# A change to a kernel

A Trainium2 kernel in raw Bass. Each change is traced through the code before it is run; then its result is given, and at the end why.

## The inputs

From the reference program:

~~~python
D_MODEL = 2048
BATCH = 1
SEQ = 256
DEPTH = 2
DEC_BATCH = 8
DEC_SEQ = 1
PAST_LEN = 1024
PAGE_SIZE = 128
CONV_CH = 1024
CONV_WIDTH = 31
CONV_STATE = CONV_WIDTH - 1
MLA_HEADS = 8
QK_NOPE = 128
QK_ROPE = 64
V_DIM = 128
MLA_WIDTH = MLA_HEADS * V_DIM
Q_LORA = 512
KV_LORA = 256
MLA_SCALE = (QK_NOPE + QK_ROPE) ** -0.5
ROPE_BASE = 10000.0
Q_BLOCK = 128
MIX_WIDTH = CONV_CH + MLA_WIDTH
IN_SPLITS = (CONV_CH, CONV_CH, CONV_CH, Q_LORA, KV_LORA, QK_ROPE, MLA_WIDTH)
IN_COLS = 3 * CONV_CH + Q_LORA + KV_LORA + QK_ROPE + MLA_WIDTH
N_MEM = 256
MEM_HEADS = 4
MEM_HEAD_DIM = 128
MEM_WIDTH = MEM_HEADS * MEM_HEAD_DIM
MEM_SCALE = MEM_HEAD_DIM ** -0.5
EPS = 1e-6
kernel_name = "hymba_conformer_mla_memxattn_step"
~~~

The reference program's inputs, by name, type and shape:

~~~text
x_prompt: float32 [1, 256, 2048]
x_sample: float32 [8, 1, 2048]
mem_prompt: float32 [1, 256, 2048]
cache_kv_latent: float32 [80, 2, 128, 256]
cache_k_rope: float32 [80, 2, 128, 64]
state_conv: float32 [8, 2, 30, 1024]
cache_mem_k: float32 [8, 2, 256, 4, 128]
cache_mem_v: float32 [8, 2, 256, 4, 128]
page_table: int32 [8, 8]
norm_mix_pre: float32 [2, 2048]
w_in: float32 [2, 2048, 4928]
conv_w: float32 [2, 31, 1024]
conv_b: float32 [2, 1024]
conv_ln_g: float32 [2, 1024]
conv_ln_b: float32 [2, 1024]
q_norm_g: float32 [2, 512]
w_uq: float32 [2, 512, 8, 192]
kv_norm_g: float32 [2, 256]
w_uk: float32 [2, 256, 8, 128]
w_uv: float32 [2, 256, 8, 128]
w_out: float32 [2, 2048, 2048]
norm_mix_post: float32 [2, 2048]
norm_x_pre: float32 [2, 2048]
norm_mem: float32 [2, 2048]
w_xq: float32 [2, 2048, 4, 128]
w_mk: float32 [2, 2048, 4, 128]
w_mv: float32 [2, 2048, 4, 128]
w_xo: float32 [2, 4, 128, 2048]
norm_x_post: float32 [2, 2048]
~~~

## The kernel

This version passes the check below. Parts that the changes do not touch are left out, as marked.

~~~python
import numpy as np
import concourse.bass as bass
from concourse import mybir
F32 = mybir.dt.float32
F32R = mybir.dt.float32r
I32 = mybir.dt.int32
ALU = mybir.AluOpType
ACT = mybir.ActivationFunctionType
AX = mybir.AxisListType.X
ds = bass.ds
P = 128
D = 2048
KC = D // P
# ... lines 14 to 16 left out
L = 2
# ... lines 18 to 25 left out
NM, MH, MD = 256, 4, 128
# ... lines 27 to 34 left out
G_MIX, G_POST, G_XPRE, G_MEM, G_XPOST, C_B, LN_G, LN_B, G_Q, G_KV = 0, 16, 32, 48, 64, 80, 88, 96, 104, 108
NPAR = 110
NU = 72
NG = 84
U_KPE, U_HEAD, U_MK, U_OUT, U_MV, U_XQ, U_XO = 6, 8, 40, 44, 60, 64, 68
NST = 2
# ... lines 41 to 43 left out
        self.sem, self.n, self.first = nc.alloc_semaphore(name), n, first
    def at(self, l, k):
        return l * self.n + (k + self.first)
class Chain:
    def __init__(self, nc, eng, name, n):
        self.eng, self.sem, self.n, self.k, self.l = eng, nc.alloc_semaphore(name), n, 0, 0
# ... lines 50 to 53 left out
    def wait(self, k=None):
# ... lines 55 to 60 left out
def build(nc, A, O):
# ... lines 62 to 67 left out
    ident = sb("ident", [P, P])
    ones = sb("ones", [P, P])
    fold = sb("fold", [P, P])
    epsv = sb("epsv", [P, 1])
# ... lines 72 to 76 left out
    parall = sb("parall", [P, L, NPAR])
# ... lines 78 to 94 left out
    sm = sb("sm", [P, 16])
# ... lines 96 to 98 left out
    def at(name, shape, off, dt=F32):
        n = int(np.prod(shape[1:])) * 4
        assert BASE + off + n <= nc.sbuf_usable_end, (name, BASE + off + n - nc.sbuf_usable_end)
        return nc.alloc_sbuf_tensor_at(name, shape, dt, offset=BASE + off)
    A0, A1, B0, B1, W = 0, ABYTES, 2 * ABYTES, 3 * ABYTES, 4 * ABYTES
    M = W + 42016
    HALF = ABYTES // 2
    Ahi = at("Ahi", [P, KC, T], A0, F32R)
    Alo = at("Alo", [P, KC, T], A1, F32R)
# ... lines 108 to 110 left out
    xsN = at("xsN", [NB, D], B1)
    memN = [at(f"memN{t}", [P, D], M + 4 * D * t) for t in range(2)]
# ... lines 113 to 115 left out
    prow = at("prow", [NPAR, L, P], B1 + 8192)
# ... lines 117 to 161 left out
    yg = at("yg", [P, KC, T], W)
# ... lines 163 to 170 left out
    R = 96 + NB
# ... lines 172 to 180 left out
    dX = at("dX", [R, NM], W + 8192)
    doX = at("doX", [R, MD], W + 9216)
# ... lines 183 to 186 left out
    U = [bank("U0"), bank("U1")]
    ST = bank("ST")
    HAB = nc.alloc_psum_tensor("HAB", [P, 1024], F32)
    HA, HB = HAB[:, 0:512], HAB[:, 512:1024]
    HC, HD, HE = (bank(n) for n in ("HC", "HD", "HE"))
    allbanks = [U[0], U[1], ST, HA, HB, HC, HD, HE]
    def S(name):
        return nc.alloc_semaphore(name)
    credited = []
    def C(name, n, first=1, natural=False):
        c = Count(nc, name, n, first)
        if not natural:
            credited.append(c)
        return c
    stage_full = [S(f"stage_full{s}") for s in range(NST)]
    split_hi = C("split_hi", NU, NST)
    split_lo = C("split_lo", NU, NST)
    unit_done = C("unit_done", NU, 2)
    u_evac = C("u_evac", NG, 2)
# ... lines 206 to 212 stand in the diff
    sq_rdy = C("sq_rdy", 8, -4, natural=True)
    stat = C("stat", 8, 0, natural=True)
    std = C("std", 7, 0, natural=True)
    rsq = C("rsq", 7, -1, natural=True)
    hf_rdy = C("hf_rdy", 4)
    h_hi = C("h_hi", 12, 0, natural=True)
# ... lines 219 to 224 left out
    ctx_load, wuvD_load, wu_load = S("ctx_load"), S("wuvD_load"), S("wu_load")
# ... lines 226 to 235 left out
    cp_load = [[S(f"cp_load{hf}_{e}") for e in range(3)] for hf in range(2)]
    kt_mm, kt_act, kt_dve = C("kt_mm", 5 * NCH), C("kt_act", 3 * NCH), C("kt_dve", 2 * NCH)
    ds_mm, dm_rdy, dex, dpT_mm, dpT_ev, do_mm, do_ev = (
        C(n, NCH) for n in ("ds_mm", "dm_rdy", "dex", "dpT_mm", "dpT_ev", "do_mm", "do_ev"))
# ... lines 240 to 246 left out
    mn_hi, mn_lo = C("mn_hi", KC), C("mn_lo", KC)
    mn_mm = C("mn_mm", 8)
    mt_mm, mt_ev = C("mt_mm", 8), C("mt_ev", 8)
    km_load = [S(f"km_load{e}") for e in range(4)]
    vm_load = S("vm_load")
    m_zero = C("m_zero", 1)
# ... lines 253 to 260 stand in the diff
    st_mk = [S("st_mk0"), S("st_mk1")]
    passed = S("passed")
    def wait_apart(eng, sem, value):
        eng.wait_ge(sem, value)
        eng.sem_inc(passed, 1)
    def bc(ap, shape):
        return ap.to_broadcast(shape)
    w_in = A["w_in"].rearrange("l (k p) n -> p (l k) n", p=P)
    w_out = A["w_out"].rearrange("l (k p) n -> p (l k) n", p=P)
    w_xq = A["w_xq"].rearrange("l (k p) h e -> p (l k) (h e)", p=P)
    w_mk = A["w_mk"].rearrange("l (k p) h e -> p (l k) (h e)", p=P)
    w_mv = A["w_mv"].rearrange("l (k p) h e -> p (l k) (h e)", p=P)
    w_xo = A["w_xo"].rearrange("l h e d -> e (l h) d")
    w_uq = A["w_uq"].rearrange("l (k p) h e -> p (l k) (h e)", p=P)
    w_uk = A["w_uk"].rearrange("l (k p) h e -> p (l k) (h e)", p=P)
    w_uv = A["w_uv"].rearrange("l (k p) h e -> p (l k) (h e)", p=P)
    lat_d = A["cache_kv_latent"].rearrange("g l t r -> t (g l) r")
    kr_d = A["cache_k_rope"].rearrange("g l t r -> t (g l) r")
    mk_d = A["cache_mem_k"].rearrange("b l (t p) h e -> p (b l t) (h e)", p=P)
    mv_d = A["cache_mem_v"].rearrange("b l (t p) h e -> p (b l t) (h e)", p=P)
# ... lines 281 to 288 left out
    state_d = A["state_conv"].rearrange("b l s c -> b (l s) c")
    state_s = A["state_conv"].rearrange("b l s c -> s (b l) c")
# ... lines 291 to 315 left out
    def turn_bank(i):
        return (HA, HB, HC, HD, HE)[i % 5]
    def y_bank(b):
        return (HA, HB) if b in (4, 6) else U
    def kt_bank(n, k):
        return (HA, HB)[(5 * n + k) % 2]
# ... lines 322 to 324 left out
    head_units += [(COL_G, H - 1), (COL_GM, H - 1)]
    block = nc.Block()
    ctx = block.__enter__()
    @block.sync
    def _(sp):
# ... lines 330 to 343 stand in the diff
            sp.wait_ge(split_hi.sem, split_hi.at(l, u - NST + 1))
            sp.wait_ge(split_lo.sem, split_lo.at(l, u - NST + 1))
            sp.dma_start(dst, src).then_inc(stage_full[s], 16)
        def block_of(s, n=P):
            return stage[:, s, 0:KC * n].rearrange("p (k n) -> p k n", n=n)
        for l in range(L):
            for j in range(6):
# ... lines 351 to 364 stand in the diff
                load(l, U_MK + j, j % NST, block_of(j % NST), w_mk[:, ds(l * KC, KC), P * j:P * (j + 1)])
            def load_out(j):
                load(l, U_OUT + j, j % NST, block_of(j % NST), w_out[:, ds(l * KC, KC), j * P:(j + 1) * P])
            load_mk(0)
            load_mk(1)
            load_pages(sp, l, 0, 0)
            load_pages(sp, l, 1, 0)
            load_mk(2)
            load_pages(sp, l, 2, 0)
            load_pages(sp, l, 3, 0)
            load_mk(3)
            load_pages(sp, l, 4, 0)
            load_pages(sp, l, 5, 0)
            load_out(0)
            load_pages(sp, l, 6, 0)
            load_out(1)
            load_pages(sp, l, 7, 0)
            load_out(2)
            load_out(3)
            sp.dma_start(O["convs"][:, l, 0:CS - 1, :], A["state_conv"][:, l, 1:CS, :]).then_inc(st_shift, 16)
            with sp.Fori(0, 3) as i:
                for j in range(4):
                    load(l, U_OUT + 4 + j + i * 4, j % NST, block_of(j % NST),
                         w_out[:, ds(l * KC, KC), ds(i * 512 + (512 + j * P), P)])
            for j in range(4):
                load(l, U_MV + j, j % NST, block_of(j % NST), w_mv[:, ds(l * KC, KC), P * j:P * (j + 1)])
            for j in range(4):
                load(l, U_XQ + j, j % NST, block_of(j % NST), w_xq[:, ds(l * KC, KC), P * j:P * (j + 1)])
            for j in range(4):
                load(l, U_XO + j, j % NST, stage[:, j % NST, :].rearrange("p (k n) -> p k n", n=512),
                     w_xo[:, ds(l * MH, MH), 512 * j:512 * (j + 1)])
        y_d = O["yp"].rearrange("a (t p) d -> p (a t) d", p=P)
        for i in range(8):
            q, t = i // 2, i % 2
            sp.wait_ge(fin_dve, 9 + i + (2 if i >= 2 else 0))
            sp.dma_start(y_d[:, t, 512 * q:512 * q + 512], yR[t][:, 512 * q:512 * q + 512]).then_inc(st_y, 16)
        sp.wait_ge(fin_act, 4)
        sp.dma_start(O["ys"].rearrange("b s d -> (b s) d"), ysN[:, :]).then_inc(st_y, 16)
        sp.wait_ge(st_y, 16 * 9)
        sp.wait_ge(st_shift, 16 * L)
    @block.gpsimd
    def _(pool):
        pool.wait_ge(setup_done, 1)
        for b in range(NB):
            q, j = b // 4, b % 4
            pool.dma_start(dmask[32 * j:32 * j + NB, q * NB:(q + 1) * NB],
# ... lines 411 to 423 stand in the diff
                               state_s[:, ds(l + L * b, 1), :].rearrange("s a c -> s (a c)")).then_inc(ctx_load, 16)
            def load_up(i, done):
                wait_apart(pool, kv_mm.sem, kv_mm.at(l, done))
                for e in range(2):
                    col = i * 2 * (DN + DR) + e * (DN + DR)
# ... lines 429 to 435 left out
            wait_apart(pool, unit_done.sem, unit_done.at(l, 4))
# ... lines 437 to 439 left out
            for i in range(3):
                if l and i < 2:
                    wait_apart(pool, unit_done.sem, unit_done.at(l, U_HEAD + 2 + 2 * i))
                    pool.dma_start(memN[i][:, :], A["mem_prompt"].rearrange("a (t p) d -> p (a t) d", p=P)[:, i, :]
# ... lines 444 to 477 left out
            wait_apart(pool, unit_done.sem, unit_done.at(l, U_XQ))
# ... lines 479 to 496 left out
    def _(pe):
        mm, tr = nc.tensor.matmul, nc.tensor.transpose
        pe.wait_ge(ident_load, 16)
        pe.wait_ge(setup_done, 1)
        def x_columns(t, q, bk):
            for c in range(4):
                k = 4 * q + c
                last = tr(bk[:, c * P:(c + 1) * P], xN[:, t, k * P:(k + 1) * P], ident[:, :])
            last.then_inc(pro_mm, 1)
        pe.wait_ge(x_load[0], 16)
        x_columns(0, 0, U[0])
        x_columns(1, 0, U[1])
        pe.wait_ge(mem_load, 16)
# ... lines 510 to 538 stand in the diff
                for c in range(CC):
                    o = (l * CC + c) * CW
                    last = tr(U[1][:, o:o + CW], cwN[l][:, c * P:(c + 1) * P], ident[0:CW, 0:CW])
            last.then_inc(taps_mm, 1)
        for l in range(L):
            def unit(u, n, hi, lo, ready=None):
                s = n % 2
                bk = U[s]
# ... lines 547 to 549 left out
                for k in range(KC):
                    if ready is not None and k % 4 == 0:
                        ready(k // 4)
                    w = slice(k * P, (k + 1) * P)
                    mm(bk[:, 0:cols], whi[:, s, w], hi[:, k, :], start=(k == 0), stop=False)
                    mm(bk[:, 0:cols], whi[:, s, w], lo[:, k, :], start=False, stop=False)
                    last = mm(bk[:, 0:cols], wlo[:, s, w], hi[:, k, :], start=False, stop=(k == KC - 1))
                last.then_inc(unit_done.sem, 1)
            def part(u, n, hi, lo, k0, k1, bk=None):
                s = n % 2
                bk = U[s] if bk is None else bk
                if k0 == 0:
                    pe.wait_ge(split_lo.sem, split_lo.at(l, u + 1))
                    if bk is U[s]:
                        pe.wait_ge(u_evac.sem, u_evac.at(l, u - 1))
                for k in range(k0, k1):
                    w = slice(k * P, (k + 1) * P)
# ... lines 567 to 569 left out
                    last = mm(o, wlo[:, s, w], hi[:, k, :], start=False, stop=(k == KC - 1))
                if k1 == KC:
                    last.then_inc(unit_done.sem, 1)
            def sums(n, tiles, prev, waits):
                pe.wait_ge(std.sem, std.at(l, prev))
                for k, x in enumerate(tiles):
                    waits(k)
                    last = mm(ST[:, 0:T], ones[:, :], x, start=(k == 0), stop=(k == len(tiles) - 1))
                last.then_inc(stat.sem, 1)
            def group(tiles, first, last_):
                for j, x in enumerate(tiles):
                    last = mm(ST[32 * j:32 * j + 32, 0:T], ones[:, 0:32], x, start=first, stop=last_)
                return last
            def combine(n, r):
                pe.wait_ge(part_ev.sem, part_ev.at(l, r))
                mm(ST[:, 0:T], ones[:, :], sqs[:, :], start=True, stop=True).then_inc(stat.sem, 1)
            Ah, Al = Ahi[:, :, :], Alo[:, :, :]
# ... lines 587 to 589 left out
            else:
# ... lines 591 to 599 left out
                part(1, 1, Ah, Al, 8, KC)
# ... lines 601 to 605 left out
            part(3, 3, Ah, Al, 8 if l == 0 else 0, KC)
# ... lines 607 to 613 left out
            def rope_keys(j):
# ... lines 615 to 619 left out
                last.then_inc(unit_done.sem, 1)
# ... lines 621 to 638 left out
            mm(HE[:, 0:T], fold[:, :], tg[:, :], start=True, stop=True).then_inc(kvt_mm.sem, 1)
# ... lines 640 to 691 left out
            def head_values(h):
                pe.wait_ge(pT_ev.sem, pT_ev.at(l, h + 1))
                mm(HC[:, 0:TP], kvS[:, TP:TP + P], pTS[:, 0:TP], start=True, stop=False)
                mm(HC[:, P:TP], kvS[:, TP + P:TP + 2 * P], pTS[:, TP:TP + P], start=False, stop=True).then_inc(att_mm.sem, 1)
# ... lines 696 to 819 left out
            tr(HD[0:NB, 384:384 + DR], kpeT[0:DR, TP:T], ident[0:DR, 0:DR]).then_inc(kvt_mm.sem, 1)
# ... lines 821 to 965 left out
            def x_values(h):
# ... lines 967 to 969 left out
                for m in range(2):
                    last = mm(HE[:, 0:TP], mvN[:, m, h, :], pX[h % 2][:, m, :], start=(m == 0), stop=(m == 1))
                last.then_inc(xv_mm.sem, 1)
            XB = (Bhi[:, :, :], Blo[:, :, :])
            def y_keys(b):
# ... lines 975 to 983 left out
                for h in range(MH):
                    for t in range(2):
                        last = tr(y_bank(b)[h // 2][:, (h % 2) * NM + t * P:(h % 2) * NM + (t + 1) * P],
                                  Kt[b][:, t, h * MD:(h + 1) * MD], ident[:, :])
                last.then_inc(kT_mm.sem, 1)
            def y_scores(b):
                pe.wait_ge(kT_act.sem, kT_act.at(l, b + 1))
                pe.wait_ge(kT_dve.sem, kT_dve.at(l, b + 1))
                if b == 0:
                    pe.wait_ge(qm_rdy.sem, qm_rdy.at(l, 1))
                    pe.wait_ge(std.sem, std.at(l, 6))
                for h in range(MH):
                    last = mm(ST[32 * h:32 * h + NB, 0:NM], qm[:, h, b, :], KTs[b % 2][:, h, :],
# ... lines 997 to 1000 left out
            part(U_XQ + 1, 1, *XB, 4, KC)
            pe.wait_ge(mt_ev.sem, mt_ev.at(l, 7))
            part(U_XQ + 2, 2, *XB, 0, 8, bk=HC)
            x_scores(0)
            part(U_XQ + 2, 2, *XB, 8, KC, bk=HC)
# ... lines 1006 to 1008 left out
            part(U_XQ + 3, 3, *XB, 8, KC)
# ... lines 1010 to 1030 left out
            wait_apart(pe, yex.sem, yex.at(l, 1))
            for t in range(2):
                last = tr(HC[:, t * P:t * P + R], dX[:, t * P:(t + 1) * P], ident[0:R, 0:R])
            last.then_inc(ypT_mm.sem, 1)
            pe.wait_ge(ypT_ev.sem, ypT_ev.at(l, 1))
            pe.wait_ge(vm_load, l * (16 * NB) + 16 * NB)
            for b in range(NB):
                for t in range(2):
                    for h in range(MH):
                        last = mm(U[0][32 * h:32 * h + NB, 0:MD], pm[:, t, h, b, :], Vt[b][:, t, h * MD:(h + 1) * MD],
# ... lines 1041 to 1047 stand in the diff
                    pe.wait_ge(fin_dve, i - 4)
                for c in range(4):
                    last = tr(turn_bank(i)[:, c * P:(c + 1) * P], xT[:, 4 * q + c, t * P:(t + 1) * P], ident[:, :])
                last.then_inc(fin_mm, 1)
            pe.wait_ge(xo_lo.sem, xo_lo.at(l, 1))
            for j in range(4):
                pe.wait_ge(split_lo.sem, split_lo.at(l, U_XO + j + 1))
                for q in range(4):
                    bl = 4 * j + q
                    pe.wait_ge(u_evac.sem, u_evac.at(l, U_XO + bl - 1))
                    for k in range(MH):
                        w = slice(k * 512 + q * P, k * 512 + (q + 1) * P)
                        o = U[bl % 2][:, 0:T]
# ... lines 1061 to 1063 left out
                    last.then_inc(unit_done.sem if q == 3 else xo_mm.sem, 1)
# ... lines 1065 to 1068 left out
        def y_turn(i):
# ... lines 1070 to 1075 left out
            bk = (HA, HB, HC, HD, HE, U[0], U[1], HA)[i]
            for c in range(4):
                last = tr(bk[:, c * P:(c + 1) * P], yg[:, 4 * q + c, t * P:(t + 1) * P], ident[:, :])
# ... lines 1079 to 1084 left out
        for t in range(2):
            mm(ST[:, t:t + 1], ssq[:, t * P:(t + 1) * P], ones[:, 0:1], start=True, stop=False)
            mm(ST[:, t:t + 1], sqt[:, 3, t * P:(t + 1) * P], ones[:, 0:1], start=False, stop=True)
        mm(ST[:, 2:2 + NB], ones[:, :], ssq[:, TP:T], start=True, stop=False)
        mm(ST[:, 2:2 + NB], ones[:, :], sqt[:, 3, TP:T], start=False, stop=True).then_inc(stat.sem, 1)
# ... lines 1090 to 1093 left out
        for q in range(4):
            if q:
                pe.wait_ge(fin_dve, (10, 13, 14)[q - 1])
            for c in range(4):
                last = tr((ST, HB, HC, HD)[q][0:NB, c * P:(c + 1) * P], xT[:, 4 * q + c, TP:T], ident[:, :])
            last.then_inc(fin_mm, 1)
    @block.scalar
    def _(act):
        A_ = nc.scalar.activation
        def copy(out, in_, scale=1.0):
            return A_(out, in_, ACT.Copy, scale=scale)
        def x_rows(t):
            return xT[:, :, t * P:(t + 1) * P]
        def bank_rows(bk):
            return bk[:, :].rearrange("p (k n) -> p k n", n=P)
# ... lines 1109 to 1119 stand in the diff
                    act.wait_ge(x_load[q], 16)
            else:
                act.wait_ge(mem_load, 16)
            if t:
                act.wait_ge(row_sq, t)
            src, r = (xN[:, t, :], P) if t < 2 else (xsN[:, :], NB)
            A_(junk[0:r, :], src, ACT.Square, accum_out=rowq[0:r, t:t + 1]).then_inc(row_sq, 1)
        def root(stat_k, l, n, scale):
            act.wait_ge(stat.sem, stat_k)
            act.wait_ge(rsq.sem, n)
            A_(stdS[:, :], ST[:, 0:T], ACT.Sqrt, scale=scale, bias=epsv[:, 0:1]).then_inc(std.sem, 1)
        def scaled_root(l, r, scale):
            act.wait_ge(sv_rdy.sem, sv_rdy.at(l, r))
            A_(stdS[:, :], stdS[:, :], ACT.Sqrt, scale=scale, bias=epsv[:, 0:1]).then_inc(std.sem, 1)
        def partial(l, r):
            act.wait_ge(part_mm.sem, part_mm.at(l, r))
            act.wait_ge(stat.sem, stat.at(l, (0, 2, 3, 4, 6)[r - 1]))
            copy(sqs[:, :], ST[:, 0:T]).then_inc(part_ev.sem, 1)
        for l in range(L):
            def hi(u, par2, part=None, half=None, ll=l):
                s = par2 % 2
                if half != 1:
                    act.wait_ge(stage_full[s], ll * (16 * NU // NST) + (u * (16 // NST) + (16 - s * (16 // NST))))
                    act.wait_ge(unit_done.sem, unit_done.at(ll, u - 1))
                if half is not None:
                    w = slice(half * D // 2, (half + 1) * D // 2)
# ... lines 1146 to 1154 left out
            def step(u, n):
                act.wait_ge(unit_done.sem, unit_done.at(l, u + 1))
# ... lines 1157 to 1160 left out
                ins.then_inc(h_hi.sem, 1)
            def normed_upper(q):
                act.wait_ge(hf_rdy.sem, hf_rdy.at(l, q + 1))
                act.wait_ge(unit_done.sem, unit_done.at(l, U_KPE + q // 2 + 1))
                copy(Ahi[:, 4 * q:4 * q + 4, :], HFX[q // 2][:, 4 * (q % 2):4 * (q % 2) + 4, :]).then_inc(h_hi.sem, 1)
            par = parall[:, l, :]
# ... lines 1167 to 1184 stand in the diff
                    raw_upper(0, q, Ahi, G_MIX, par)
                    A_(yg[:, 4 * q:4 * q + 4, :], xT[:, 4 * q:4 * q + 4, :], ACT.Square).then_inc(sq_rdy.sem, 1)
                    if q == 1:
                        hi(1, 1)
            for j in range(6):
                step(j, j)
                if j + 2 < 6:
                    hi(j + 2, j)
                else:
# ... lines 1194 to 1203 stand in the diff
                if l == 0 and j == 1:
                    act.wait_ge(stat.sem, stat.at(0, 1))
                    copy(rsx[:, :], ST[:, 0:T]).then_inc(std.sem, 1)
                if l and j == 0:
                    partial(l, 1)
                    root(stat.at(l, 1), l, rsq.at(l, 0), 1.0 / (32 * D))
                if j == 2:
                    scaled_root(l, 1, 1.0 / KVL)
                if j == 4:
                    act.wait_ge(kvt_mm.sem, kvt_mm.at(l, 1))
                    copy(kvO[:, :, :].rearrange("p t r -> p (t r)"), HE[:, :]).then_inc(kvt_ev.sem, 1)
# ... lines 1215 to 1220 left out
            copy(tg[:, :], HE[:, 0:T]).then_inc(u_evac.sem, 1)
# ... lines 1222 to 1225 left out
            copy(qpr[:, :], HE[:, 0:T])
            for r in range(4):
                ins = copy(qsw[32 * (r ^ 1):32 * (r ^ 1) + 32, :], HE[32 * r:32 * r + 32, 0:T])
            ins.then_inc(kvt_ev.sem, 1)
            def up_copies(h):
                act.wait_ge(wkT_mm.sem, wkT_mm.at(l, h + 1))
                copy(wukTS[:, :], HD[:, 0:256]).then_inc(wkT_ev.sem, 1)
                if h % 2 == 0:
                    act.wait_ge(qp_mm.sem, qp_mm.at(l, h // 2 + 1))
                    copy(qpr[:, :], HB[:, 0:T])
                    for r in range(4):
                        ins = copy(qsw[32 * (r ^ 1):32 * (r ^ 1) + 32, :], HB[32 * r:32 * r + 32, 0:T])
                    ins.then_inc(qp_ev.sem, 1)
                act.wait_ge(qn_mm.sem, qn_mm.at(l, h + 1))
                copy(qnS[:, :], HA[:, 0:T]).then_inc(qn_ev.sem, 1)
                act.wait_ge(kv_mm.sem, kv_mm.at(l, h + 1))
                copy(kvS[:, :], HC[:, :]).then_inc(kv_ev.sem, 1)
            def glu_halves(u, h, n):
                if n == 0:
                    act.wait_ge(glu.sem, glu.at(l, h))
                    copy(a2[:, :], U[0][:, 0:T], 0.5).then_inc(u_evac.sem, 1)
                else:
                    A_(tb[:, :], U[1][:, 0:T], ACT.Tanh, scale=0.5).then_inc(u_evac.sem, 1)
            def gate_halves(h, n):
# ... lines 1250 to 1253 left out
                A_(tg[:, :], U[n][:, 0:T], ACT.Tanh, scale=0.5)
                copy(g2[:, :], U[n][:, 0:T], 0.5).then_inc(u_evac.sem, 1)
            def head_exps(h):
                act.wait_ge(m_rdy.sem, m_rdy.at(l, 2 * h + 1))
                A_(sS[:, 0:P], sS[:, 0:P], ACT.Exp, scale=SCALE, bias=sm[:, 2:3], accum_out=sm[:, 4:5])
                A_(sS[:, P:384], sS[:, P:384], ACT.Exp, scale=SCALE, bias=sm[:, 3:4], accum_out=sm[:, 5:6]
                   ).then_inc(ex_rdy.sem, 1)
            def head_norms(h):
                act.wait_ge(m_rdy.sem, m_rdy.at(l, 2 * h + 2))
                copy(sS[:, 0:P], sS[:, 0:P], sm[:, 6:7])
                copy(sS[:, P:384], sS[:, P:384], sm[:, 7:8]).then_inc(p_rdy.sem, 1)
            def turn_copies(h):
                act.wait_ge(pT_mm.sem, pT_mm.at(l, h + 1))
                copy(pTS[:, :], HE[:, 0:384]).then_inc(pT_ev.sem, 1)
# ... lines 1268 to 1275 left out
            for q in range(4):
                act.wait_ge(ctx_mm.sem, ctx_mm.at(l, q + 1))
                copy(convctx[:, 2 * q:2 * q + 2, :, :].rearrange("p c b s -> p (c b s)"),
                     (HA, HB, HC, HD)[q][:, 0:480]).then_inc(ctx_ev.sem, 1)
            if l == 0:
                act.wait_ge(mem_load, 16 * 5)
                act.wait_ge(row_sq, 4)
                act.wait_ge(taps_ev, 1)
                for t in range(2):
                    if t:
                        act.wait_ge(mem_sq, 1)
                    A_(junkM[:, :], memN[t][:, :], ACT.Square, accum_out=rowq[:, t:t + 1]).then_inc(mem_sq, 1)
                act.wait_ge(mem_sq, 2)
                A_(rowq[:, 4:6], rowq[:, 0:2], ACT.Sqrt, scale=1.0 / D, bias=epsv[:, 0:1]).then_inc(mem_sq, 1)
# ... lines 1290 to 1347 left out
            def mk_unit(s):
                step(U_MK + s, s)
                copy(mkT[:, s, :], U[s % 2][:, 0:NM]).then_inc(u_evac.sem, 1)
            def new_columns(q):
                act.wait_ge(ut_mm.sem, ut_mm.at(l, q + 1))
                copy(uT[:, 512 * q:512 * (q + 1)], (ST, HB)[q][0:CS + NB, :]).then_inc(ut_ev.sem, 1)
# ... lines 1354 to 1459 left out
            copy(oR[0:R, :], HA[0:R, 0:KVL]).then_inc(mfd_hi.sem, 1)
            act.wait_ge(mfd_rdy.sem, mfd_rdy.at(l, 1))
            copy(Bhi[:, CC:KC, TP:T], mfd[:, :, :]).then_inc(mfd_hi.sem, 1)
# ... lines 1463 to 1484 left out
            def mem_out(s):
# ... lines 1486 to 1489 left out
                copy(dst, (HC, HE)[s % 2][:, 0:NM].rearrange("p (t n) -> p t n", n=MD)).then_inc(mt_ev.sem, 1)
            root(stat.at(l, 6), l, rsq.at(l, 4), 1.0 / D)
            for s in range(4):
# ... lines 1493 to 1495 left out
                copy(mvT[:, s % 2, :], U[s % 2][:, 0:NM]).then_inc(u_evac.sem, 1)
# ... lines 1497 to 1507 left out
            def x_probs(h):
# ... lines 1509 to 1511 left out
                for t in range(2):
                    ins = A_(sX[h % 2][:, t, :], (HA, HB)[h % 2][:, t * NM:(t + 1) * NM], ACT.Exp, scale=MSCALE,
                             bias=sm[:, 2 + t:3 + t], accum_out=sm[:, 4 + t:5 + t])
                ins.then_inc(xex.sem, 1)
            def x_upper(h):
                act.wait_ge(xv_mm.sem, xv_mm.at(l, h + 1))
                copy(XOhi[:, h, 0:TP], HE[:, 0:TP]).then_inc(xo_hi.sem, 1)
# ... lines 1519 to 1523 left out
            for h in range(MH):
# ... lines 1525 to 1529 left out
                if h == 0:
                    root(stat.at(l, 7), l, rsq.at(l, 5), 1.0 / (32 * D))
# ... lines 1532 to 1556 left out
            x_move(3)
            act.wait_ge(ym_rdy.sem, ym_rdy.at(l, 1))
            A_(dX[:, :], ST[0:R, 0:NM], ACT.Exp, scale=MSCALE, bias=sm[0:R, 8:9], accum_out=sm[0:R, 9:10]
               ).then_inc(yex.sem, 1)
            x_upper(3)
            root_table(6)
# ... lines 1563 to 1569 stand in the diff
                if q == 3:
                    step(U_XO + j, j)
                else:
                    act.wait_ge(xo_mm.sem, xo_mm.at(l, 3 * j + q + 1))
                block_out(1, bl, G_XPOST)
                if bl in (3, 7):
# ... lines 1576 to 1582 left out
            if l < L - 1:
                root(stat.at(l, 8), l, rsq.at(l, 6), 1.0 / D)
        act.wait_ge(stat.sem, stat.at(L - 1, 8))
        act.wait_ge(rsq.sem, rsq.at(L - 1, 6))
        A_(stdS[:, 0:2 + NB], ST[:, 0:2 + NB], ACT.Sqrt, scale=1.0 / D, bias=epsv[:, 0:1]).then_inc(std.sem, 1)
        for q in range(4):
            act.wait_ge(fin_mm, 17 + q)
            copy(ysN[:, 512 * q:512 * q + 512], (ST, HB, HC, HD)[q][0:NB, :]).then_inc(fin_act, 1)
    @block.vector
    def _(dve):
# ... lines 1593 to 1595 left out
        V.memset(epsv[:, :], EPS)
# ... lines 1597 to 1600 left out
        for a in range(2):
            V.tensor_tensor(fold[:, DR * a:DR * a + DR], ident[:, 0:DR], ident[:, DR:2 * DR], ALU.add)
        def x_evac(g, t, q, bk):
            dve.wait_ge(pro_mm, g)
            V.tensor_copy(xT[:, 4 * q:4 * q + 4, t * P:(t + 1) * P], bk[:, :].rearrange("p (k n) -> p k n", n=P)
                          ).then_inc(pro_dve, 1)
        for l in range(L):
# ... lines 1608 to 1623 left out
            def raw_lower(q0, q, dst, hi_t, gain):
                dve.wait_ge(h_hi.sem, h_hi.at(l, q0 + q + 1))
                for c in range(4):
                    k = 4 * q + c
                    ins = V.scalar_tensor_tensor(dst[:, k, :], xT[:, k, :], par[:, gain + k:gain + k + 1],
                                                 hi_t[:, k, :].bitcast(F32), ALU.mult, ALU.subtract)
                ins.then_inc(h_lo.sem, 1)
            def normed(q):
                for c in range(4):
                    k = 4 * q + c
                    ins = V.scalar_tensor_tensor(HFX[q // 2][:, 4 * (q % 2) + c, :], xT[:, k, :],
                                                 par[:, G_MIX + k:G_MIX + k + 1], rsx[:, :], ALU.mult, ALU.mult)
                ins.then_inc(hf_rdy.sem, 1)
            def normed_lower(q):
                dve.wait_ge(h_hi.sem, h_hi.at(l, 4 + q + 1))
                V.tensor_tensor(Alo[:, 4 * q:4 * q + 4, :], HFX[q // 2][:, 4 * (q % 2):4 * (q % 2) + 4, :],
                                Ahi[:, 4 * q:4 * q + 4, :].bitcast(F32), ALU.subtract).then_inc(h_lo.sem, 1)
            def scaled_stat(n):
                dve.wait_ge(stat.sem, stat.at(l, n))
                dve.wait_ge(rsq.sem, rsq.at(l, n - 1))
                ch.step(V.tensor_tensor(stdS[:, :], ST[:, 0:T], rsx[:, :], ALU.mult))
# ... lines 1645 to 1650 left out
            par = parall[:, l, :]
            cw = cwall[:, l, :].rearrange("p (c k) -> p c k", k=CW)
            if l == 0:
                x_evac(1, 0, 0, U[0])
                dve.wait_ge(pro_mm, 3)
                V.tensor_copy(xT[:, :, TP:T], HA[:, 0:KC * NB].rearrange("p (k n) -> p k n", n=NB)).then_inc(pro_dve, 1)
# ... lines 1657 to 1673 stand in the diff
                if l and j == 0:
                    recip(1, rsx)
                if l == 0 and j == 0:
                    dve.wait_ge(row_sq, 4)
                    V.reciprocal(rowr[:, 0:3], rowq[:, 4:7]).then_inc(row_r, 1)
                    dve.wait_ge(row_r, 1)
                    for t in range(2):
                        V.tensor_scalar(diag[:, t * P:(t + 1) * P], ident[:, :], rowr[:, t:t + 1], None, ALU.mult)
                    V.tensor_scalar(diag[0:NB, TP:T], ident[0:NB, 0:NB], rowr[0:NB, 2:3], None, ALU.mult).then_inc(row_diag, 1)
# ... lines 1683 to 1705 left out
            if l == 0:
                dve.wait_ge(taps_mm, 1)
                V.tensor_copy(cwall[:, :, :].rearrange("p l n -> p (l n)"), U[1][:, 0:L * CC * CW]).then_inc(taps_ev, 1)
# ... lines 1709 to 1724 left out
            def memory_rows(t):
# ... lines 1726 to 1731 left out
                ins = V.tensor_scalar(memN[t][:, :], memN[t][:, :], rowr[:, t:t + 1], None, ALU.mult)
# ... lines 1733 to 1762 left out
            def head_max(h):
# ... lines 1764 to 1770 left out
                V.tensor_scalar(sm[:, 2:4], sm[:, 0:2], -SCALE, None, ALU.mult).then_inc(m_rdy.sem, 1)
# ... lines 1772 to 1774 left out
            def head_recip(h):
                dve.wait_ge(ex_rdy.sem, ex_rdy.at(l, h + 1))
                V.reciprocal(sm[:, 6:8], sm[:, 4:6]).then_inc(m_rdy.sem, 1)
# ... lines 1778 to 1780 left out
            def head_gate(h, n):
# ... lines 1782 to 1786 left out
                V.tensor_tensor(mf[:, :], HC[:, 0:TP], sg[:, 0:TP], ALU.mult).then_inc(mf_rdy.sem, 1)
# ... lines 1788 to 1869 left out
            def d_out(n):
                g, e = n % 4, n % 2
                dve.wait_ge(do_mm.sem, do_mm.at(l, n + 1))
                if g == 0:
                    ch.step(V.tensor_tensor(smD[:, e, 7:8], smD[:, e, 3:4], smD[:, e, 4:5], ALU.add))
                    V.tensor_copy(oR[:, :], HE[:, 0:KVL]).then_inc(do_ev.sem, 1)
# ... lines 1876 to 1911 left out
            def mean_off():
                dve.wait_ge(stat.sem, stat.at(l, 4))
                dve.wait_ge(kv_rdy.sem, kv_rdy.at(l, 1))
                V.tensor_scalar(rs[:, :], ST[:, 0:T], -1.0 / (32 * CONV_CH), None, ALU.mult).then_inc(mean_rdy.sem, 1)
# ... lines 1916 to 2050 left out
            def x_query(h):
                dve.wait_ge(unit_done.sem, unit_done.at(l, U_XQ + h + 1))
                V.tensor_tensor(qX[:, h, :], (HC if h == 2 else U[h % 2])[:, 0:T], rs[:, :], ALU.mult).then_inc(u_evac.sem, 1)
# ... lines 2054 to 2061 left out
            def x_max(h):
# ... lines 2063 to 2065 left out
                V.tensor_scalar(sm[:, 2:4], sm[:, 0:2], -MSCALE, None, ALU.mult).then_inc(xm_rdy.sem, 1)
# ... lines 2067 to 2099 left out
            V.tensor_copy(qm[:, :, :, :].rearrange("p h b c -> p h (b c)")[:, :, 0:NB * NB:NB + 1], qX[:, :, TP:T]
                          ).then_inc(qm_rdy.sem, 1)
# ... lines 2102 to 2116 left out
            V.tensor_scalar(sm[0:R, 8:9], sm[0:R, 10:11], -MSCALE, None, ALU.mult).then_inc(ym_rdy.sem, 1)
            dve.wait_ge(ypT_mm.sem, ypT_mm.at(l, 1))
# ... lines 2119 to 2121 left out
            ins.then_inc(ypT_ev.sem, 1)
            x_out(3)
            dve.wait_ge(yex.sem, yex.at(l, 1))
            V.reciprocal(sm[0:R, 11:12], sm[0:R, 9:10]).then_inc(yr_rdy.sem, 1)
# ... lines 2126 to 2201 left out
~~~

## The check

Each version is built for the chip and then run in the instruction-level simulator with its race detector on. The run must end, and the outputs must be finite and agree with the reference within bounds. A version can fail by a data race, a semaphore race, a deadlock, NaN or inf, wrong values, a read of memory that it has not written, or a refusal by the build. The simulator fills memory that was never written with NaN and refuses most reads of bytes that still belong to an earlier tile.

## Change 1, to the kernel above

~~~diff
--- before.py
+++ after.py
@@ -206,7 +206,7 @@
     xo_mm = C("xo_mm", 12)
     ident_load, const_load, mem_load, mem_again = S("ident_load"), S("const_load"), S("mem_load"), S("mem_again")
     x_load = [S(f"x_load{q}") for q in range(4)]
-    row_load, taps_load = S("row_load"), S("taps_load")
+    mix_load, row_load, taps_load = S("mix_load"), S("row_load"), S("taps_load")
     pro_mm, pro_act, pro_dve, setup_done = S("pro_mm"), S("pro_act"), S("pro_dve"), S("setup_done")
     row_sq, row_r, row_diag = S("row_sq"), S("row_r"), S("row_diag")
     mem_sq, mem_scl, taps_mm, taps_ev = S("mem_sq"), S("mem_scl"), S("taps_mm"), S("taps_ev")
@@ -253,8 +253,9 @@
     xs_mm, xm_rdy, xex, xp_rdy, xT_mm, xT_ev, xv_mm, xv_ev = (
         C(n, MH) for n in ("xs_mm", "xm_rdy", "xex", "xp_rdy", "xT_mm", "xT_ev", "xv_mm", "xv_ev"))
     kT_mm, kT_act, kT_dve, ys_mm = (C(n, NB) for n in ("kT_mm", "kT_act", "kT_dve", "ys_mm"))
-    qm_rdy, ym_rdy, yex, yr_rdy, ypT_mm, ypT_ev, yo_mm, yo_ev, yoT_mm = (
-        C(n, 1) for n in ("qm_rdy", "ym_rdy", "yex", "yr_rdy", "ypT_mm", "ypT_ev", "yo_mm", "yo_ev", "yoT_mm"))
+    qm_rdy, ym_rdy, yex, yr_rdy, ypT_mm, ypT_ev, yo_ev = (
+        C(n, 1) for n in ("qm_rdy", "ym_rdy", "yex", "yr_rdy", "ypT_mm", "ypT_ev", "yo_ev"))
+    yo_mm = C("yo_mm", 2)
     xo_hi, xo_lo = C("xo_hi", MH + 1), C("xo_lo", 1)
     fin_mm, fin_act, fin_dve = S("fin_mm"), S("fin_act"), S("fin_dve")
     st_lat, st_conv, st_y, st_shift = S("st_lat"), S("st_conv"), S("st_y"), S("st_shift")
@@ -330,14 +331,19 @@
         sp.dma_start(ident[:, :], A["c_ident"]).then_inc(ident_load, 16)
         x_d = A["x_prompt"].rearrange("a (t p) d -> p (a t) d", p=P)
         mem_d = A["mem_prompt"].rearrange("a (t p) d -> p (a t) d", p=P)
-        for q in range(4):
+        def load_x(q):
             w = slice(512 * q, 512 * q + 512)
             sp.dma_start(xN[:, :, w], x_d[:, :, w]).then_inc(x_load[q], 16)
-            if q == 0:
-                sp.dma_start(xsN[:, :], A["x_sample"].rearrange("b s d -> (b s) d")).then_inc(mem_load, 16)
-        for j in range(NST):
+        def load_first(j):
             sp.dma_start(stage[:, j, :].rearrange("p (k n) -> p k n", n=P), w_in[:, 0:KC, COL_KV + P * j:COL_KV + P * (j + 1)]
                          ).then_inc(stage_full[j], 16)
+        load_x(0)
+        sp.dma_start(xsN[:, :], A["x_sample"].rearrange("b s d -> (b s) d")).then_inc(mem_load, 16)
+        load_x(1)
+        load_first(0)
+        load_x(2)
+        load_x(3)
+        load_first(1)
         for c in credited:
             sp.sem_inc(c.sem, c.first)
         def load(l, u, s, dst, src):
@@ -351,14 +357,15 @@
                 col = COL_KV + P * j if j < 2 else COL_Q + P * (j - 2)
                 if l or j >= NST:
                     load(l, j, j % NST, block_of(j % NST), w_in[:, ds(l * KC, KC), col:col + P])
-                if l == 0 and j >= 2:
-                    t, w = j % 2, slice((j // 4) * (D // 2), (j // 4 + 1) * (D // 2))
-                    sp.dma_start(memN[t][:, w], mem_d[:, t, w]).then_inc(mem_load, 16)
             if l == 0:
                 sp.wait_ge(const_load, 16 * 12)
             for j in range(2):
                 dst = stage[:, j, 0:8 * DR].rearrange("p (k n) -> p k n", n=DR)
                 load(l, U_KPE + j, j, dst, w_in[:, ds(l * KC + 8 * j, 8), COL_KPE:COL_KPE + DR])
+            if l == 0:
+                for t in range(2):
+                    for w in (slice(0, D // 2), slice(D // 2, D)):
+                        sp.dma_start(memN[t][:, w], mem_d[:, t, w]).then_inc(mem_load, 16)
             for j, (col, h) in enumerate(head_units):
                 load(l, U_HEAD + j, j % NST, block_of(j % NST), w_in[:, ds(l * KC, KC), col + h * P:col + (h + 1) * P])
             def load_mk(j):
@@ -411,13 +418,14 @@
                            A["c_dmask"][32 * (j % 2):32 * (j % 2) + NB, (b // 2) * NB:(b // 2 + 1) * NB]
                            ).then_inc(const_load, 16)
         pool.dma_start(ptab[:, :], A["page_table"].rearrange("(a b) g -> a (b g)", a=1)).then_inc(const_load, 16)
+        wait_apart(pool, unit_done.sem, unit_done.at(0, 1))
         for t, n in ((cosT, "c_cos"), (sinT, "c_sin"), (cmask, "c_mask")):
             pool.dma_start(t[:, :], A[n]).then_inc(const_load, 16)
         for l in range(L):
             pool.dma_start(cwN[l][:, :], A["conv_w"][l]).then_inc(taps_load, 16)
         pool.wait_ge(const_load, 16 * 12)
         for l in range(L):
-            wait_apart(pool, unit_done.sem, unit_done.at(l, 1 + l))
+            wait_apart(pool, unit_done.sem, unit_done.at(l, 2))
             for b in range(NB):
                 t = b // 4
                 pool.dma_start(ctxN[30 * (b % 4):30 * (b % 4) + 30, t, :],
@@ -510,29 +518,30 @@
         for c in range(KC):
             last = tr(HA[:, c * NB:(c + 1) * NB], xsN[:, c * P:(c + 1) * P], ident[0:NB, 0:NB])
         last.then_inc(pro_mm, 1)
-        pe.wait_ge(row_load, 16 * 10)
-        for l in range(L):
-            last = tr(HE[:, l * NPAR:(l + 1) * NPAR], prow[:, l, :], ident[0:NPAR, 0:NPAR])
-        last.then_inc(pro_mm, 1)
+        pe.wait_ge(mix_load, 16)
+        tr(HE[:, 0:KC], prow[0:KC, 0, :], ident[0:KC, 0:KC]).then_inc(pro_mm, 1)
         pe.wait_ge(x_load[1], 16)
         x_columns(0, 1, HB)
         x_columns(1, 1, HC)
         pe.wait_ge(x_load[2], 16)
         x_columns(0, 2, HD)
-        pe.wait_ge(pro_dve, 1)
-        x_columns(1, 2, U[0])
+        x_columns(1, 2, ST)
         pe.wait_ge(x_load[3], 16)
-        pe.wait_ge(pro_act, 1)
-        x_columns(0, 3, U[1])
+        pe.wait_ge(pro_dve, 2)
+        x_columns(0, 3, HA)
         pe.wait_ge(pro_dve, 3)
         x_columns(1, 3, HB)
+        pe.wait_ge(row_load, 16 * 9)
+        pe.wait_ge(pro_act, 2)
+        for l in range(L):
+            o = KC + l * NPAR
+            last = tr(HE[:, o:o + NPAR], prow[:, l, :], ident[0:NPAR, 0:NPAR])
+        last.then_inc(pro_mm, 1)
         def row_factors():
             pe.wait_ge(row_diag, 1)
             for t in range(2):
                 mm(ST[:, t * P:(t + 1) * P], ones[:, :], diag[:, t * P:(t + 1) * P], start=True, stop=True)
             mm(ST[:, TP:T], ones[0:NB, :], diag[0:NB, TP:T], start=True, stop=True).then_inc(stat.sem, 1)
-        pe.wait_ge(pro_act, 3)
-        pe.wait_ge(pro_dve, 7)
         def tap_columns():
             pe.wait_ge(taps_load, 16 * L)
             for l in range(L):
@@ -1041,7 +1050,7 @@
                                   start=(b + t == 0), stop=(b == NB - 1 and t == 1))
             last.then_inc(yo_mm.sem, 1)
             wait_apart(pe, yo_ev.sem, yo_ev.at(l, 1))
-            tr(HC[:, 256:256 + R], doX[:, :], ident[0:R, 0:R]).then_inc(yoT_mm.sem, 1)
+            tr(HC[:, 256:256 + R], doX[:, :], ident[0:R, 0:R]).then_inc(yo_mm.sem, 1)
             def x_turn(i):
                 q, t = i // 2, i % 2
                 if i >= 5:
@@ -1109,11 +1118,13 @@
         for name, r, n in (("norm_mix_pre", G_MIX, 16), ("norm_mix_post", G_POST, 16), ("norm_x_pre", G_XPRE, 16),
                            ("norm_mem", G_MEM, 16), ("norm_x_post", G_XPOST, 16), ("conv_b", C_B, 8),
                            ("conv_ln_g", LN_G, 8), ("conv_ln_b", LN_B, 8), ("q_norm_g", G_Q, 4), ("kv_norm_g", G_KV, 2)):
-            act.dma_start(prow[r:r + n, :, :], A[name].rearrange("l (c p) -> c l p", p=P)).then_inc(row_load, 16)
+            act.dma_start(prow[r:r + n, :, :], A[name].rearrange("l (c p) -> c l p", p=P)
+                          ).then_inc(mix_load if r == G_MIX else row_load, 16)
         def x_evac(g, q, bk):
             act.wait_ge(pro_mm, g)
             copy(x_rows(1)[:, 4 * q:4 * q + 4, :], bank_rows(bk)).then_inc(pro_act, 1)
         act.wait_ge(setup_done, 1)
+        copy(sm[:, 13:14], epsv[:, 0:1])
         def row_squares(t):
             if t < 2:
                 for q in range(4):
@@ -1167,18 +1178,21 @@
             if l == 0:
                 x_evac(2, 0, U[1])
                 act.wait_ge(pro_mm, 4)
-                copy(parall[:, :, :].rearrange("p l n -> p (l n)"), HE[:, 0:L * NPAR]).then_inc(pro_act, 1)
+                copy(parall[:, 0, 0:KC], HE[:, 0:KC]).then_inc(pro_act, 1)
                 for q in range(4):
-                    act.wait_ge(pro_dve, (2, 3, 5, 7)[q])
-                    act.wait_ge(pro_act, 2 if q == 0 else 3)
+                    act.wait_ge(pro_dve, q + 2)
+                    act.wait_ge(pro_act, q + 2)
                     raw_upper(0, q, Ahi, G_MIX, par)
+                    if q < 3:
+                        x_evac((6, 8, 10)[q], q + 1, (HC, ST, HB)[q])
                     if q == 0:
-                        x_evac(6, 1, HC)
-                    if q == 2:
                         hi(0, 0)
                 hi(1, 1)
+                act.wait_ge(pro_mm, 11)
+                copy(parall[:, 0, KC:NPAR], HE[:, 2 * KC:KC + NPAR])
+                copy(parall[:, 1, :], HE[:, KC + NPAR:KC + 2 * NPAR]).then_inc(pro_act, 1)
+                act.wait_ge(pro_act, 6)
                 row_squares(0)
-                row_squares(1)
             else:
                 for q in range(4):
                     act.wait_ge(x_upd.sem, x_upd.at(l, q - 3))
@@ -1194,10 +1208,9 @@
                     hi(j + 2, j, part=1)
                 raw = kvT[:, j, :] if j < 2 else qT[:, j - 2, :]
                 copy(raw, U[j % 2][:, 0:T])
-                if l == 0 and j == 0:
-                    act.wait_ge(row_sq, 2)
                 A_(sqq[:, j, :], U[j % 2][:, 0:T], ACT.Square).then_inc(u_evac.sem, 2 if j == 5 else 1)
                 if l == 0 and j == 0:
+                    row_squares(1)
                     row_squares(2)
                     act.wait_ge(row_sq, 3)
                     A_(rowq[:, 4:7], rowq[:, 0:3], ACT.Sqrt, scale=1.0 / D, bias=epsv[:, 0:1]).then_inc(row_sq, 1)
@@ -1563,7 +1576,7 @@
             act.wait_ge(yr_rdy.sem, yr_rdy.at(l, 1))
             act.wait_ge(yo_mm.sem, yo_mm.at(l, 1))
             copy(doX[:, :], U[0][0:R, 0:MD], sm[0:R, 11:12]).then_inc(yo_ev.sem, 1)
-            act.wait_ge(yoT_mm.sem, yoT_mm.at(l, 1))
+            act.wait_ge(yo_mm.sem, yo_mm.at(l, 2))
             copy(XOhi[:, :, TP:T], HC[:, 256:384].rearrange("p (h x) -> p h x", x=32)[:, :, 0:NB]).then_inc(xo_hi.sem, 1)
             for bl in range(16):
                 j, q = bl // 4, bl % 4
@@ -1657,17 +1670,16 @@
                 x_evac(5, 0, 1, HB)
                 raw_lower(0, 0, Alo, Ahi, G_MIX)
                 x_evac(7, 0, 2, HD)
-                x_evac(8, 1, 2, U[0])
-                raw_lower(0, 1, Alo, Ahi, G_MIX)
-                x_evac(9, 0, 3, U[1])
-                x_evac(10, 1, 3, HB)
-                raw_lower(0, 2, Alo, Ahi, G_MIX)
                 lo(0, 0)
-                raw_lower(0, 3, Alo, Ahi, G_MIX)
+                x_evac(9, 0, 3, HA)
+                for q in range(1, 4):
+                    raw_lower(0, q, Alo, Ahi, G_MIX)
                 lo(1, 1)
             else:
                 raw_lower(0, 3, Alo, Ahi, G_MIX)
                 lo(1, 1)
+            if l == 0:
+                dve.wait_ge(pro_act, 6)
             ch.step(V.tensor_scalar(lnh[:, :], par[:, LN_G:LN_G + 16], 0.5, None, ALU.mult))
             for j in range(6):
                 lo(j + 2, j, part=None if j + 2 < 6 else 1)
~~~

### Trace

1. The diff, in order. It adds semaphore `mix_load`. `yo_mm` becomes a count of 2 and `yoT_mm` goes. The sync queue interleaves `load_x` and `load_first`, and the four `memN` loads move behind the `U_KPE` loads. The pool queue waits for unit 0 before `cosT`, `sinT`, `cmask` and `cwN`, and for unit 1 before `ctxN`. PE transposes 16 parameter rows first, puts x columns in HB, HC, HD, ST, HA, HB, then transposes all rows into HE from column 16; two closing waits go. PE's `yoT_mm` increment becomes `yo_mm`. ACT splits the row loads over two semaphores, writes `sm[:, 13:14]`, copies `parall` in pieces, takes x evacuations from HC, ST, HB, and moves `row_squares(1)` behind step 0 without the `row_sq` 2 wait. ACT's last wait becomes `yo_mm.at(l, 2)`. DVE evacuates HB, HD, HA and waits `pro_act` 6 before `lnh`.

2. `pro_mm` numbering. PE gives 1 = U[0], 2 = U[1], 3 = HA (xs), 4 = HE (mix), 5 = HB, 6 = HC, 7 = HD, 8 = ST, 9 = HA, 10 = HB, 11 = HE. DVE waits 1, 3, 5, 7, 9 on U[0], HA, HB, HD, HA. ACT waits 2, 4, 6, 8, 10, 11 on U[1], HE, HC, ST, HB, HE. Every group has one reader. The (q, t) pairs agree: DVE takes t=0 for q=0..3, and ACT's `x_rows(1)` takes t=1 for q=0..3. All increments come from PE, whose matmuls complete in order.

3. Bank reuse inside the prologue. The second write of HA follows `pro_dve` 2, the xs copy. The second write of HB follows `pro_dve` 3, `x_evac(5, ..., HB)`. The second write of HE follows `pro_act` 2, the copy of its first 16 columns. Because collisions go by bank and quadrant rather than by address, this last wait is needed even though the columns differ, and it is present.

4. Are the removed waits `pro_act` 3 and `pro_dve` 7 still needed? Unit 0 writes U[0], covered by `pro_dve` 2. Unit 1 writes U[1], covered by `pro_act` 2. ST is next written by `row_factors`, which waits `row_diag`; that needs `row_sq` 4, from ACT after all its x evacuations and its HE copy. DVE's HD and HA evacuations precede `row_diag` on DVE. Seen HE uses, such as the `kvT` transposes, need copies that ACT makes after `pro_act` 6. The part sequence for l=0 is left out, so its intermediate waits cannot be read. `pro_dve` now ends at 5 and `pro_act` at 6; no printed wait asks for more.

5. Counts on ACT. `x_evac(2)` gives `pro_act` 1 and the gain copy 2. q=0 waits `pro_dve` 2 and `pro_act` 2; then `x_evac(6)` gives 3. q=1 waits 3 and 3, then `x_evac(8)` gives 4. q=2 waits 4 and 4, then `x_evac(10)` gives 5. q=3 waits 5 and 5. DVE gives 1 (t=0, q=0), 2 (xs), 3 (q=1), 4 (q=2), 5 (q=3). Each `raw_upper` therefore has its three pieces of `xT`. DVE's `raw_lower(q)` waits `h_hi` q+1, which carries the same facts, including its own earlier writes.

6. Can this order lock? DVE: `x_evac(5)`, `raw_lower(0)`, `x_evac(7)`, `lo(0, 0)`, `x_evac(9)`. `lo(0, 0)` needs `hi(0, 0)`, which ACT does right after `x_evac(6)`. ACT q=3 needs `pro_dve` 5, behind `lo(0, 0)`: already satisfiable. `hi(0, 0)` needs `stage_full[0]` at 16 and `unit_done` at 1, a credit; `hi(1, 1)` needs 8 + 8 = 16 on `stage_full[1]`. PE needs `pro_dve` 3 for group 10, which DVE gives before any wait on a later group. PE's `row_load` has nine DMAs, 144, matching 16 * 9. No cycle.

7. Parameter columns. Layer 0 lands in HE at 16..125 and layer 1 at 126..235. `HE[:, 2 * KC:KC + NPAR]` is 32..125, 94 columns, for `parall[:, 0, 16:110]`, also 94. Layer 1 reads 126..235, 110 columns. The first transpose reads `prow[0:16, 0, :]`, filled by the only load with r == G_MIX. The big transpose needs rows 0..15 as well, and `mix_load` was already waited on by PE. DVE's first use of other columns, `lnh`, sits behind `pro_act` 6; earlier uses stay in `G_MIX` 0..15 of layer 0.

8. Pool waits. `unit_done.at(0, 1)` = 0 + 1 + 2 = 3, credit 2 plus unit 0. Does unit 0 need anything from pool behind that wait? Printed needs are x, stage, parameters and ident, none of them. Sync's wait for 192 on `const_load` comes after the loads for units 2..5, which need only splits of units 0..3. 8 + 1 + 3 = 12 DMAs. `tap_columns` needs `cwN`; its call is left out, but it likely comes after unit 5. `ctxN` for l=0 waits 4 instead of 3, a stricter bound; for l=1 it stays 76.

9. `memN`. `mem_load` totals 16 + 4 * 16 = 80, the value ACT waits for. `load(l, U_KPE + 1, ...)` waits for unit 5 to be split, so the DMAs go later. Nothing ACT must do before that depends on `mem_load` 80. Whether another tensor lives at `M` in that window is in lines left out.

10. `row_squares(1)` after step 0. `xN` and `junk` are declared in lines left out. Could `sqq[:, 0]` share bytes with `junk`? The earlier code ran `row_squares(2)` after that square, writing eight partitions of `junk` over its full row; an overlap would have spoilt the sum. Could `ctxN` land on `xN`? The earlier wait for unit 0 was not ordered after `row_squares` either, so an overlap would have raced already. Could `sqq` or `kvT` overlay `xN`? The removed wait might hint at it, but no printed line shows it. The sequence itself holds: `row_sq` 1, then t=1 waits 1, t=2 waits 2, then 3 before the root, 4 after. DVE's reciprocal waits 4.

11. `yo_mm` with n=2, first=1: at(0, 1)=2, at(0, 2)=3, at(1, 1)=4, at(1, 2)=5. PE increments twice a layer from credit 1, giving 2, 3, 4, 5. PE waits `yo_ev` between them, so the first wait cannot be met by the second increment. No printed reader of `yoT_mm` remains.

12. `copy(sm[:, 13:14], epsv[:, 0:1])` follows `setup_done`; the `epsv` memset stands in DVE's setup, though the increment's own line is left out. Printed uses of `sm` reach column 11. SBUF operands of one column are legal on ACT.

13. Weighing: banks, counts and queue orders agree wherever printed. The riskiest new access is the late read of `xN[:, 1, :]` by `row_squares(1)`, after the first write of `sqq` and `kvT`; step 10 finds no overlap that printed lines support. The riskiest bank write is the second one into HE, closed by `pe.wait_ge(pro_act, 2)`. The forecast is a pass, with the hidden memory layout as the remaining doubt.

Verdict before the run: it passes the check (chance of passing: 75 in 100).

### Result

The version failed with a data race.

~~~text
RaceCondition: Single-core race (core 0)
READ(xN_53) without proper synchronization with prior op WRITE(sqq_68) which is Activation instruction #40, but this READ is only synchronized with Activation instructions through #37.
Prior Instruction I-13061 : ACT Activation out=[dt.float32@sqq_68_set:[[1584, 128], [1, 264]]] in=[dt.float32@U0_set:[[512, 128], [1, 264]], 0, 1, 0] func=ActivationFunctionType.Square  update:S[u_evac]++1
Current Instruction I-13067 : ACT Activation wait:S[row_sq]>=1 out=[dt.bfloat16@junk_58_set:[[2048, 128], [1, 2048]], dt.float32@rowq_set+1:[[8, 128], [1, 1]]] in=[dt.float32@xN_53_set+2048:[[4096, 128], [1, 2048]], 0, 1, 0] func=ActivationFunctionType.Square  update:S[row_sq]++1
~~~

## Trying a fix

The read is `row_squares(1)`: `xN_53_set+2048` is `xN[:, 1, :]`. The prior write, Activation #40, is the j == 0 Square into `sqq[:, 0, :]`. The read waits only for `row_sq` 1, which reaches #37, likely `row_squares(0)`. The message shows that `sqq` shares bytes with `xN`, which step 10 raised and dropped. Before the change, `row_squares(1)` ran first, and `row_sq` 2 held the Square. Moving that call behind the Square set the fault off. A wait for #40 alone would leave the read with overwritten data. The read must precede the write, with `row_sq` 2 between them. Placing it after `hi(2, 0)` and before the `kvT` copy keeps it behind step 0 and keeps its old order against `kvT`. `row_squares(2)` reads `xsN` and may stay.

~~~diff
--- before.py
+++ after.py
@@ -1208,8 +1208,11 @@
                     hi(j + 2, j, part=1)
                 raw = kvT[:, j, :] if j < 2 else qT[:, j - 2, :]
+                if l == 0 and j == 0:
+                    row_squares(1)
                 copy(raw, U[j % 2][:, 0:T])
+                if l == 0 and j == 0:
+                    act.wait_ge(row_sq, 2)
                 A_(sqq[:, j, :], U[j % 2][:, 0:T], ACT.Square).then_inc(u_evac.sem, 2 if j == 5 else 1)
                 if l == 0 and j == 0:
-                    row_squares(1)
                     row_squares(2)
                     act.wait_ge(row_sq, 3)
~~~

Both row sums finish before the first write of `sqq`, and the counts on `row_sq` stay 1, 2, 3, 4. `row_squares(1)` waits only for loads and `row_sq` 1, so no cycle arises. Its read still comes later than before the change, behind step 0 and `hi(2, 0)`; a tensor in left-out lines that lies over `xN` or `junk` and was ordered through those could race. Hidden faults of the other moves remain possible, but a pass is likelier. Chance of passing: 82 in 100.

The patched version passed the check.

The run confirms that the first square of `sqq` may follow both reads of `xN`. The patch cures the fault and keeps `row_squares(1)` behind step 0. It gives up having the `kvT` copy and the square of unit 0 come before that call. The run did not test the call's place before the `kvT` copy and the `row_sq` 2 wait apart. The patched version was not run on a chip.

## Why change 1 failed

The rule, from the message, is that the checker wants a synchronised order even between two ACT instructions that touch the same bytes when one of them writes. Before the change, with the read first, program order and `act.wait_ge(row_sq, 2)` gave that order.

A chip would likely be harmed too. The Trainium skill's TensorE page calls the ScalarE queue strict FIFO, so the write starts first there and the read likely meets overwritten bytes. `rowq[:, 1:2]`, and the row factors made from it, would likely be finite but wrong (not run).

The trace in hindsight. Step 10 went wrong. It asked whether `sqq` could overlay `xN`, noted that the removed wait "might hint at it", and closed with "no printed line shows it". It assumed that the deleted wait protected nothing.

In the kernel before the change, that wait stands directly before `A_(sqq[:, j, :], U[j % 2][:, 0:T], ACT.Square)`. The instructions that it waits for read `xN`, write `junk` and write `rowq`. Step 10 itself argued against an overlap of `sqq` with `junk`. `rowq` is read later by the Sqrt over `rowq[:, 0:3]`, so an overwrite there would spoil it. The read of `xN` is what remains for the wait to protect.

Step 13 named the right access as the riskiest, yet let it pass. The counts recomputed from the printed lines, among them `mem_load` 80, `unit_done` 3 and 76, and `yo_mm` 2 to 5, hold.

To carry over. When a change deletes a wait just before a write and moves a counted instruction past that write, list what the awaited instructions read and write. Treat a shared-memory overwrite as the wait's purpose unless the code rules it out.
